# Transformer layer: gated FFNs around block-softmax and stick-breaking attention branches

A Trainium2 kernel in Tile, and a series of changes to it. Each change is traced through the code, then its result is given.

The kernel streams 376 weight tiles of 128 x 512 through `Weights`, which splits each one on ScalarE and VectorE into a high and a low float32r part; `mm3` multiplies three of the four part products on TensorE into PSUM. A first gated FFN updates the residual `h`, two attention branches with sigmoid gates are merged and projected, a second FFN follows, and a final RMS norm is stored. Every `unit` issues three matmuls, calls `weave.tick()` and pumps the weight stream, so generators such as `inv_rms`, `transpose_hidden`, `turn` and the two `lane` tasks are issued between the matmuls. Tiles share slots by tag (`acc`, `y` and `pr` in PSUM, `big`, `f`, `r`, `tok` and `raw` in SBUF). A value must be written earlier in the code than it is read, and a slot must be released by work that does not stand behind the write waiting for it.

## The kernel

This version passes the check below.

~~~python
from contextlib import ExitStack
import concourse.bass as bass
import concourse.tile as tile
from concourse import mybir
from concourse.masks import make_identity
from concourse._compat import with_exitstack
F32 = mybir.dt.float32
F32R = mybir.dt.float32r
BF16 = mybir.dt.bfloat16
I32 = mybir.dt.int32
AF = mybir.ActivationFunctionType
ALU = mybir.AluOpType
AX = mybir.AxisListType
PSUM = bass.MemoryType.PSUM
P = 128
T = 256
D = 1024
FF = 2816
KD = D // P
FB = FF // 256
KF = FF // P
HD = 64
NH = 8
EPS = 1e-6
NEG = -1e30
CH = 2
N_TILES = 376
W_IN = FB * KD + 2 * KF
W_BR = W_IN + 10 * KD
W_OUT = W_BR + 16
W_FFN2 = W_OUT + 2 * KD
TAIL = 4
WB = 10
AHEAD = 7
INV_FREQ = [
    float.fromhex(s)
    for s in (
        "0x1.0p+0", "0x1.8d275ep-3", "0x1.34119p-5", "0x1.ddee9cp-8",
        "0x1.72ba44p-10", "0x1.1f91fp-12", "0x1.be2188p-15", "0x1.5a0f4ep-17",
    )
]
def _inv_two_pi_pieces(n):
    from fractions import Fraction
    rest = 1 / Fraction(
        "6.283185307179586476925286766559005768394338798750211641949889184615632812572417997256"
    )
    out = []
    for _ in range(n):
        e = 0
        while rest * Fraction(2) ** e < 2048:
            e += 1
        piece = Fraction(int(rest * Fraction(2) ** e)) / Fraction(2) ** e
        out.append(float(piece))
        rest -= piece
    return out
TURNS = _inv_two_pi_pieces(5)
TWO_PI = 6.2831850
class Weave:
    def __init__(self):
        self.now = 0
        self.tasks = []
    def add(self, gen, delay=0, long=False):
        self.tasks.append([self.now + delay, gen, long])
    def _step(self, task):
        try:
            d = next(task[1])
        except StopIteration:
            self.tasks.remove(task)
            return True
        task[0] = self.now + max(d, 1)
        return d > 0
    def tick(self):
        self.now += 1
        for task in sorted(self.tasks, key=lambda task: task[2]):
            if task[0] <= self.now and self._step(task):
                return
    def flush(self, long=False):
        while any(long or not task[2] for task in self.tasks):
            self.now += 1
            for task in list(self.tasks):
                if long or not task[2]:
                    self._step(task)
class Weights:
    def __init__(self, nc, pool, stream, gain, bufs, ahead):
        self.nc, self.pool, self.stream, self.gain = nc, pool, stream, gain
        self.bufs, self.ahead = bufs, ahead
        self.loaded = self.ready = self.freed = self.at = 0
        self.raw, self.parts = {}, {}
    def load(self, n):
        while self.loaded < min(n, N_TILES // CH):
            c = self.loaded
            raw = self.pool.tile([P, CH * 512], F32, name=f"raw{c}", tag="raw", bufs=3)
            for j in range(CH if c < 4 else 1):
                s = slice(j * 512, (j + 1) * 512) if c < 4 else slice(0, CH * 512)
                self.nc.sync.dma_start(raw[:, s], self.stream[c, :, s])
            self.raw[c] = raw
            self.loaded += 1
    def split(self):
        i = self.ready
        self.load(i // CH + 1)
        raw = self.raw[i // CH][:, i % CH * 512:i % CH * 512 + 512]
        hi = self.pool.tile([P, 512], F32R, name=f"wh{i}", tag="wh", bufs=self.bufs)
        lo = self.pool.tile([P, 512], F32R, name=f"wl{i}", tag="wl", bufs=self.bufs)
        g = self.gain(i)
        if g is None:
            self.nc.scalar.copy(hi, raw)
            self.nc.vector.tensor_sub(lo, raw, hi.bitcast(F32))
        else:
            self.nc.scalar.activation(hi, raw, AF.Copy, scale=g)
            self.nc.vector.scalar_tensor_tensor(lo, raw, g, hi.bitcast(F32), op0=ALU.mult, op1=ALU.subtract)
        self.parts[i] = hi, lo
        self.ready += 1
        if i % CH == CH - 1:
            del self.raw[i // CH]
            self.load(i // CH + 1 + 3)
    def pump(self):
        if self.ready < min(self.freed + self.bufs, self.at + self.ahead, N_TILES):
            self.split()
    def get(self, i):
        self.at = max(self.at, i)
        while self.ready <= i:
            assert self.ready < self.freed + self.bufs
            self.split()
        return self.parts[i]
    def done(self, i):
        assert i == self.freed
        self.freed += 1
        del self.parts[i]
@with_exitstack
def hybrid_layer_kernel(ctx, tc, x, pos, gains, g_final, bgate, wstream, out):
    nc = tc.nc
    ctx.enter_context(tc.manual_schedule())
    consts = ctx.enter_context(tc.tile_pool(name="consts", bufs=1))
    wpool = ctx.enter_context(tc.tile_pool(name="wpool", bufs=1))
    work = ctx.enter_context(tc.tile_pool(name="work", bufs=1))
    psum = ctx.enter_context(tc.tile_pool(name="psum", bufs=1, space=PSUM))
    def acc_bank(nm):
        return psum.tile([P, 512], F32, name=nm, tag="acc", bufs=3)
    def y_bank(nm):
        return psum.tile([P, 512], F32, name=nm, tag="y", bufs=1)
    def two_banks(nm):
        return psum.tile([P, 1024], F32, name=nm, tag="pr", bufs=2)
    def big(nm, dt=F32R):
        return work.tile([P, 1024], dt, name=nm, tag="big", bufs=24)
    def wide(nm, w=768):
        return work.tile([P, w], F32, name=nm, tag="f", bufs=4)
    def wide_r(nm):
        return work.tile([P, 768], F32R, name=nm, tag="r", bufs=4)
    def row512(nm):
        return work.tile([P, 512], F32, name=nm, tag="tok", bufs=4)
    h = [consts.tile([P, D], F32, name=f"h{t}") for t in range(2)]
    gk = consts.tile([P, 3 * KD], F32, name="gk")
    posi = consts.tile([P, 2], I32, name="posi")
    def gain(i):
        for n, (lo, hi) in enumerate(((0, FB * KD), (W_IN, W_BR), (W_FFN2, W_FFN2 + FB * KD))):
            if lo <= i < hi:
                k = n * KD + (i - lo) % KD
                return gk[:, k:k + 1]
        return None
    W = Weights(nc, wpool, wstream, gain, WB, AHEAD)
    def load_x(t, c):
        s = slice(c * 512, c * 512 + 512)
        nc.sync.dma_start(h[t][:, s], x[t * P:(t + 1) * P, s])
    load_x(0, 0)
    nc.sync.dma_start(gk, gains)
    load_x(0, 1)
    W.load(2)
    load_x(1, 0)
    W.load(3)
    load_x(1, 1)
    nc.sync.dma_start(posi, pos)
    nc.scalar.preload_act_table_set("silu_and_others")
    zeros = consts.tile([P, 512], BF16, name="zeros")
    nc.vector.memset(zeros, 0.0)
    ident = consts.tile([P, P], F32, name="ident")
    make_identity(nc, ident)
    identb = consts.tile([P, P], BF16, name="identb")
    nc.gpsimd.tensor_copy(identb, ident)
    mask_a = consts.tile([P, 2, P], BF16, name="mask_a")
    nc.gpsimd.memset(mask_a, 0.0)
    mask_b = consts.tile([P, 2, P], BF16, name="mask_b")
    nc.gpsimd.memset(mask_b, 0.0)
    for j in range(2):
        nc.gpsimd.affine_select(out=mask_a[:, j, :], in_=mask_a[:, j, :], compare_op=ALU.is_ge, fill=NEG,
                                base=0, pattern=[[-1, P]], channel_multiplier=1)
        nc.gpsimd.affine_select(out=mask_b[:, j, :], in_=mask_b[:, j, :], compare_op=ALU.is_gt, fill=NEG,
                                base=0, pattern=[[1, P]], channel_multiplier=-1)
    ones_f = wide("ones_f", 256)
    nc.gpsimd.memset(ones_f, -1.0)
    nc.gpsimd.affine_select(out=ones_f[:, 0:P], in_=ones_f[:, 0:P], compare_op=ALU.is_ge, fill=0.0,
                            base=0, pattern=[[-1, P]], channel_multiplier=1)
    sums = consts.tile([P, 2 * P], F32R, name="sums")
    nc.gpsimd.tensor_copy(sums, ones_f)
    tri, ones = sums[:, 0:P], sums[:, P:2 * P]
    warm = y_bank("warm")
    def keep_warm(n):
        for _ in range(n):
            nc.tensor.matmul(warm, zeros[:, 0:P], zeros, start=True, stop=True)
    weave = Weave()
    def mm3(o, ah, al, w, first, last):
        wh, wl = w
        nc.tensor.matmul(o, ah, wh, start=first, stop=False)
        nc.tensor.matmul(o, ah, wl, start=False, stop=False)
        nc.tensor.matmul(o, al, wh, start=False, stop=last)
    def unit(o, a, w, first, last):
        mm3(o, a[0], a[1], w, first, last)
        weave.tick()
        W.pump()
    def split(dst_h, dst_l, src, hi_engine=None):
        (hi_engine or nc.scalar.copy)(dst_h, src)
        nc.vector.tensor_sub(dst_l, src, dst_h.bitcast(F32))
    def square(t, ms, cols):
        junk = work.tile([P, D], BF16, name=f"sq_{ms.name}", tag="junk", bufs=1)
        nc.scalar.activation(junk[:, cols], h[t][:, cols], AF.Square, scale=1.0 / 32.0, accum_out=ms)
    def inv_rms(t, nm, r):
        v = consts.tile([P, 4], F32, name=f"v_{nm}{t}")
        m, e = v[:, 0:1], v[:, 1:2]
        square(t, m, slice(0, D))
        yield 4
        nc.vector.tensor_scalar(m, m, EPS, None, op0=ALU.add)
        nc.vector.tensor_scalar(r.bitcast(I32), m.bitcast(I32), -0.5, 1597463007.0, op0=ALU.mult, op1=ALU.add)
        for _ in range(3):
            nc.gpsimd.tensor_mul(e, r, r)
            nc.gpsimd.tensor_mul(e, e, m)
            nc.gpsimd.tensor_scalar(e, e, -0.5, 1.5, op0=ALU.mult, op1=ALU.add)
            nc.gpsimd.tensor_mul(r, r, e)
    class Normed:
        def __init__(self, t, nm):
            self.t, self.nm = t, nm
            self.parts = big(f"{nm}h{t}"), big(f"{nm}l{t}")
            self.r = consts.tile([P, 1], F32, name=f"r_{nm}{t}")
            self.tp = two_banks(f"tp_{nm}{t}")
        def half(self, c, src=None):
            s = slice(c * 512, c * 512 + 512)
            src = h[self.t][:, s] if src is None else src
            for k in range(4):
                nc.tensor.transpose(self.tp[:, c * 512 + k * P:c * 512 + (k + 1) * P], src[:, k * P:(k + 1) * P], ident)
            split(self.parts[0][:, s], self.parts[1][:, s], self.tp[:, s])
        def rms(self, delay=0):
            weave.add(inv_rms(self.t, self.nm, self.r), delay)
        def blk(self, k):
            return [q[:, k * P:(k + 1) * P] for q in self.parts]
    def lagged(n, lag):
        for k in range(n + lag):
            if k < n:
                yield 0, k
            if k >= lag:
                yield 1, k - lag
    def ffn(base, xn, nm, on_half, last=False):
        hts = []
        def hidden(b, banks):
            def evac(t):
                sh = wide(f"sh_{nm}{b}_{t}", 512)
                nc.scalar.activation(sh[:, 0:256], banks[t][:, 0:256], AF.Silu, scale=xn[t].r)
                nc.vector.scalar_tensor_tensor(sh[:, 256:512], banks[t][:, 256:512], xn[t].r, sh[:, 0:256],
                                               op0=ALU.mult, op1=ALU.mult)
                return sh
            return evac
        def transpose_hidden(b, shs):
            tp = two_banks(f"htp_{nm}{b}")
            for j in range(2):
                for t in range(2):
                    nc.tensor.transpose(tp[:, j * 256 + t * P:j * 256 + (t + 1) * P],
                                        shs[t][:, 256 + j * P:256 + (j + 1) * P], ident)
            s = slice(b % 2 * 512, b % 2 * 512 + 512)
            split(hts[b // 2][0][:, s], hts[b // 2][1][:, s], tp[:, 0:512])
            return
            yield
        for b in range(FB):
            if b % 2 == 0:
                hts.append((big(f"hth_{nm}{b}"), big(f"htl_{nm}{b}")))
            banks = {}
            evac = hidden(b, banks)
            shs = [None, None]
            for t, k in lagged(KD, KD if b == 0 else 2):
                if k == 0:
                    banks[t] = acc_bank(f"gu_{nm}{b}_{t}")
                i = base + b * KD + k
                unit(banks[t], xn[t].blk(k), W.get(i), k == 0, k == KD - 1)
                if t == 1:
                    W.done(i)
                if k == KD - 1:
                    shs[t] = evac(t)
            weave.add(transpose_hidden(b, shs), 4)
        base += FB * KD
        banks = {}
        def out_bank(t, c):
            if (t, c) not in banks:
                if (t, c) != (1, 1):
                    banks[t, c] = acc_bank(f"dn_{nm}{t}{c}")
                else:
                    banks[t, c] = two_banks(f"dn_{nm}{t}{c}") if last else y_bank(f"dn_{nm}{t}{c}")
            return banks[t, c]
        def down(t, c, k, i, piece=None):
            o = k % 4 * 256 + t * P
            ht = [q[:, o:o + P] for q in hts[k // 4]]
            w = W.get(i)
            bank = out_bank(t, c)
            if (t, c) == (1, 1) and last:
                for j in range(2) if piece is None else (piece,):
                    mm3(bank[:, j * 512:j * 512 + 256], *ht, [q[:, j * 256:j * 256 + 256] for q in w], k == 0, k == KF - 1)
                weave.tick()
                W.pump()
            else:
                unit(bank, ht, w, k == 0, k == KF - 1)
        def residual(t, c, piece=None):
            if piece is None:
                ps, s = banks[t, c][:, 0:512], slice(c * 512, c * 512 + 512)
            else:
                ps = banks[t, c][:, piece * 512:piece * 512 + 256]
                s = slice(c * 512 + piece * 256, c * 512 + piece * 256 + 256)
            nc.vector.scalar_tensor_tensor(h[t][:, s], ps, 0.5, h[t][:, s], op0=ALU.mult, op1=ALU.add)
        head = KF - TAIL
        for k in range(head):
            for c in range(2):
                for t in range(2):
                    down(t, c, k, base + 2 * k + c)
                W.done(base + 2 * k + c)
        weave.flush()
        for t in range(2):
            for c in range(2):
                pieces = (0, 1) if last and (t, c) == (1, 1) else (None,)
                for piece in pieces:
                    for k in range(head, KF):
                        i = base + 2 * head + c * TAIL + k - head
                        down(t, c, k, i, piece)
                        if t == 1 and piece in (None, 1):
                            W.done(i)
                    residual(t, c, piece)
                    on_half(t, c, piece)
    xn = [Normed(t, "x") for t in range(2)]
    keep_warm(7)
    xn[0].half(0)
    W.split()
    xn[0].half(1)
    keep_warm(6)
    W.split()
    xn[0].rms(1)
    def start_t1():
        for c in range(2):
            xn[1].half(c)
            yield 2
        xn[1].rms(1)
    weave.add(start_t1(), 3)
    cos = consts.tile([P, 2, 16], F32, name="cos")
    sin = consts.tile([P, 2, 16], F32, name="sin")
    def rope_tables():
        g = nc.vector
        pf = consts.tile([P, 2], F32, name="pf")
        g.tensor_copy(pf, posi)
        ang = consts.tile([P, 8, 2], F32, name="ang")
        for i in range(8):
            g.tensor_scalar(ang[:, i, :], pf, INV_FREQ[i], None, op0=ALU.mult)
        yield 1
        ang2 = ang.rearrange("p i t -> p (i t)")
        ah = consts.tile([P, 16], F32R, name="ah")
        g.tensor_copy(ah, ang2)
        parts = consts.tile([P, 2, 16], F32, name="aparts")
        yield 1
        g.tensor_copy(parts[:, 0, :], ah.bitcast(F32))
        g.tensor_sub(parts[:, 1, :], ang2, ah.bitcast(F32))
        parts2 = parts.rearrange("p a b -> p (a b)")
        pr = consts.tile([P, 5, 32], F32, name="pr")
        yield 1
        for i, c in enumerate(TURNS):
            g.tensor_scalar(pr[:, i, :], parts2, c, None, op0=ALU.mult)
        pr2 = pr.rearrange("p a b -> p (a b)")
        rnd = consts.tile([P, 160], F32, name="rnd")
        yield 1
        for magic in (1.5 * 2.0 ** 34, 1.5 * 2.0 ** 23):
            g.tensor_scalar(rnd, pr2, magic, -magic, op0=ALU.add, op1=ALU.add)
            yield 1
            g.tensor_sub(pr2, pr2, rnd)
            yield 1
        f = consts.tile([P, 2, 16], F32, name="turns")
        f2 = f.rearrange("p a b -> p (a b)")
        g.tensor_add(f2, pr[:, 4, :], pr[:, 3, :])
        for i in (2, 1, 0):
            yield 1
            g.tensor_add(f2, f2, pr[:, i, :])
        sc = consts.tile([P, 2, 16], F32, name="sc_turns")
        yield 1
        g.tensor_add(sc[:, 0, :], f[:, 1, :], f[:, 0, :])
        yield 1
        g.tensor_scalar(sc[:, 1, :], sc[:, 0, :], 0.25, None, op0=ALU.add)
        sc2 = sc.rearrange("p a b -> p (a b)")
        magic = 1.5 * 2.0 ** 23
        yield 1
        g.tensor_scalar(rnd[:, 0:32], sc2, magic, -magic, op0=ALU.add, op1=ALU.add)
        yield 1
        g.tensor_sub(sc2, sc2, rnd[:, 0:32])
        trig = consts.tile([P, 2, 8, 2], F32, name="trig")
        yield 2
        nc.scalar.activation(trig.rearrange("p a i t -> p (a i t)"), sc2, AF.Sin, scale=TWO_PI)
        yield 2
        for t in range(2):
            for half in range(2):
                s = slice(half * 8, half * 8 + 8)
                g.tensor_copy(cos[:, t, s], trig[:, 1, :, t])
                g.tensor_scalar(sin[:, t, s], trig[:, 0, :, t], 1.0 if half else -1.0, None, op0=ALU.mult)
    weave.add(rope_tables(), 30)
    un = [None, None]
    def next_norm(dst, nm):
        def on_half(t, c, piece=None):
            def go():
                if dst[t] is None:
                    dst[t] = Normed(t, nm)
                dst[t].half(c)
                if c == 1:
                    dst[t].rms(1)
                return
                yield
            weave.add(go(), 2)
        return on_half
    ffn(0, xn, "f1", next_norm(un, "u"))
    nc.scalar.preload_act_table_set("natural_log_exp_and_others")
    rq = [consts.tile([P, 1], F32, name=f"rq{t}") for t in range(2)]
    def project(bi, evac):
        banks = {}
        for t, k in lagged(KD, KD if bi == 0 else 2):
            if k == 0:
                banks[t] = acc_bank(f"in{bi}_{t}")
                if bi == 0 and t == 1:
                    weave.flush()
            i = W_IN + bi * KD + k
            unit(banks[t], un[t].blk(k), W.get(i), k == 0, k == KD - 1)
            if t == 1:
                W.done(i)
            if k == KD - 1:
                evac(t, banks[t])
    def rotate(dst, t):
        d3 = dst.rearrange("p (h d) -> p h d", d=HD)
        t1 = work.tile([P, NH, 16], F32, name=f"t1_{dst.name}", tag="rot1", bufs=2)
        t2 = work.tile([P, NH, 16], F32, name=f"t2_{dst.name}", tag="rot2", bufs=2)
        g = nc.gpsimd
        g.tensor_mul(t1, d3[:, :, 0:16], cos[:, t, :].unsqueeze(1).to_broadcast([P, NH, 16]))
        g.tensor_mul(t2[:, :, 0:8], d3[:, :, 8:16], sin[:, t, 0:8].unsqueeze(1).to_broadcast([P, NH, 8]))
        g.tensor_mul(t2[:, :, 8:16], d3[:, :, 0:8], sin[:, t, 8:16].unsqueeze(1).to_broadcast([P, NH, 8]))
        g.tensor_add(d3[:, :, 0:16], t1, t2)
    def heads(b0, nm, res, rotary, diagonal):
        for j, which in enumerate("qk"):
            src = {}
            def evac(t, ps, j=j, which=which, src=src):
                dst = row512(f"{which}{nm}{t}")
                if j == 0:
                    if nm == "a":
                        nc.gpsimd.tensor_scalar(rq[t], un[t].r, 0.125, None, op0=ALU.mult)
                    nc.scalar.activation(dst, ps, AF.Copy, scale=rq[t])
                else:
                    nc.scalar.activation(dst, ps, AF.Copy, scale=un[t].r)
                if rotary:
                    rotate(dst, t)
                src[t] = dst
            def turn(which=which, src=src):
                tp = two_banks(f"{which}tp{nm}")
                for pr in range(4):
                    for t in range(2):
                        nc.tensor.transpose(tp[:, pr * 256 + t * P:pr * 256 + (t + 1) * P], src[t][:, pr * P:(pr + 1) * P], ident)
                if which != diagonal:
                    parts = big(f"{which}Th{nm}"), big(f"{which}Tl{nm}")
                    for c in range(2):
                        s = slice(c * 512, c * 512 + 512)
                        split(parts[0][:, s], parts[1][:, s], tp[:, s])
                    res[which] = [[q[:, pr * 256:(pr + 1) * 256] for q in parts] for pr in range(4)]
                else:
                    tp4 = tp.rearrange("p (c t) -> p c t", t=256)
                    for c in range(2):
                        for j in range(2):
                            rows = slice(j * HD, j * HD + HD)
                            dst = [q[rows].rearrange("p (c j t) -> p c j t", c=2, j=2)[:, :, j, :] for q in res["bd"][c]]
                            split(dst[0], dst[1], tp4[rows, c * 2:c * 2 + 2, :])
                    res[which] = [[q[:, pr % 2 * 512:pr % 2 * 512 + 512] for q in res["bd"][pr // 2]] for pr in range(4)]
                return
                yield
            if which == diagonal:
                res["bd"] = [(big(f"bdh{nm}{c}"), big(f"bdl{nm}{c}")) for c in range(2)]
                for c in range(2):
                    for q in res["bd"][c]:
                        for half in range(2):
                            q5 = q[half * HD:(half + 1) * HD].rearrange("p (c j t) -> p c j t", c=2, j=2)
                            nc.gpsimd.memset(q5[:, :, 1 - half, :].bitcast(F32), 0.0)
            project(b0 + j, evac)
            weave.add(turn(), 4)
        vs = big(f"vh{nm}"), big(f"vl{nm}")
        def evac_v(t, ps):
            s = slice(t * 512, t * 512 + 512)
            nc.scalar.activation(vs[0][:, s], ps, AF.Copy, scale=un[t].r)
            nc.vector.scalar_tensor_tensor(vs[1][:, s], ps, un[t].r, vs[0][:, s].bitcast(F32),
                                           op0=ALU.mult, op1=ALU.subtract)
            if t == 1:
                res["v"] = [[q[:, s * 512:(s + 1) * 512] for q in vs] for s in range(2)]
        project(b0 + 2, evac_v)
    def pass3(o, a, b, first, last):
        for i, (p, q) in enumerate(((0, 0), (0, 1), (1, 0))):
            nc.tensor.matmul(o, a[p], b[q], start=first and i == 0, stop=last and i == 2, skip_group_check=True)
    def two(ap, w):
        return ap.rearrange("p (j w) -> p j w", w=w)
    def values(pr, v, w0, w1, y, nm):
        ps = y_bank(f"y_{nm}{pr}")
        ps2 = two(ps, 256)
        pc = slice(pr * P, pr * P + P)
        pass3(ps2, [q[:, pc] for q in v[0]], w0, True, False)
        pass3(ps2[:, :, 128:256], [q[:, pc] for q in v[1]], w1, False, True)
        cs = slice(pr * 256, pr * 256 + 256)
        for j in range(2):
            rows = slice(j * HD, j * HD + HD)
            split(y[0][rows, cs], y[1][rows, cs], ps[rows, j * 256:j * 256 + 256])
    def moba_pair(pr, a, y):
        while "q" not in a or "k" not in a:
            yield 0
        q, k = a["q"][pr], a["k"][pr]
        S = two_banks(f"S{pr}")
        pass3(S[:, 0:512], [e[:, 128:256] for e in q], k, True, False)
        nc.tensor.matmul(two(S[:, 0:512], 256)[:, :, 128:256], identb, mask_a, start=False, stop=True, skip_group_check=True)
        pass3(two(S[:, 512:768], 128), [e[:, 0:128] for e in q], [two(e, 256)[:, :, 0:128] for e in k], True, False)
        nc.tensor.matmul(two(S[:, 512:768], 128), identb, mask_a, start=False, stop=True, skip_group_check=True)
        st = consts.tile([P, 12], F32, name=f"st{pr}")
        nc.vector.reduce_max(st[:, 0:2], two(S[:, 0:512], 256), axis=AX.X, negate=True)
        nc.vector.reduce_max(st[:, 2:4], two(S[:, 512:768], 128), axis=AX.X, negate=True)
        p = wide(f"p{pr}")
        pieces = [slice(0, 256), slice(256, 512), slice(512, 640), slice(640, 768)]
        for i, s in enumerate(pieces):
            nc.scalar.activation(p[:, s], S[:, s], AF.Exp, bias=st[:, i:i + 1], accum_out=st[:, 4 + i:5 + i])
        yield 4
        nc.vector.reciprocal(st[:, 8:12], st[:, 4:8])
        for i, s in enumerate(pieces):
            nc.vector.tensor_scalar(p[:, s], p[:, s], st[:, 8 + i:9 + i], None, op0=ALU.mult)
        yield 4
        tp = two_banks(f"ptp{pr}")
        for i, o in enumerate((512, 0, 128, 640, 256, 384)):
            nc.tensor.transpose(tp[:, i * P:(i + 1) * P], p[:, o:o + P], ident)
        ph, pl = wide_r(f"ph{pr}"), wide_r(f"pl{pr}")
        split(ph, pl, tp[:, 0:768])
        yield 4
        while "v" not in a:
            yield 0
        w = [two(e, 384) for e in (ph, pl)]
        values(pr, a["v"], [e[:, :, 0:256] for e in w], [e[:, :, 256:384] for e in w], y, "a")
    def stick_pair(pr, b, y):
        while "q" not in b or "k" not in b:
            yield 0
        q, k = b["q"][pr], b["k"][pr]
        z = two_banks(f"z{pr}")
        z0, z1 = two(z[:, 0:512], 256), two(z[:, 512:768], 128)
        pass3(z[:, 0:512], [e[:, 0:128] for e in k], q, True, False)
        nc.tensor.matmul(z0[:, :, 0:128], identb, mask_b, start=False, stop=False, skip_group_check=True)
        pass3(z1, [e[:, 128:256] for e in k], [two(e, 256)[:, :, 128:256] for e in q], True, False)
        nc.tensor.matmul(z1, identb, mask_b, start=False, stop=False, skip_group_check=True)
        zz = z[:, 0:768]
        e = wide(f"e{pr}")
        nc.scalar.activation(e, zz, AF.Abs)
        nc.scalar.activation(e, e, AF.Exp, scale=-1.0)
        nc.scalar.activation(e, e, AF.Ln, bias=1.0)
        yield 5
        sp = wide(f"sp{pr}")
        nc.vector.scalar_tensor_tensor(sp, zz, 0.0, e, op0=ALU.max, op1=ALU.add)
        sh, sl = wide_r(f"sh{pr}"), wide_r(f"sl{pr}")
        split(sh, sl, sp, nc.vector.tensor_copy)
        yield 4
        for i, s in enumerate((sh, sl)):
            s1 = two(s[:, 512:768], 128)
            nc.tensor.matmul(z[:, 0:512], tri, s[:, 0:512], start=False, stop=False, skip_group_check=True)
            nc.tensor.matmul(z1, tri, s1, start=False, stop=i == 1, skip_group_check=True)
            nc.tensor.matmul(z0[:, :, 128:256], ones, s1, start=False, stop=i == 1, skip_group_check=True)
        w = wide(f"w{pr}")
        nc.scalar.activation(w, zz, AF.Exp)
        yield 4
        wh, wl = wide_r(f"wwh{pr}"), wide_r(f"wwl{pr}")
        split(wh, wl, w, nc.vector.tensor_copy)
        yield 4
        while "v" not in b:
            yield 0
        values(pr, b["v"], [two(e[:, 0:512], 256) for e in (wh, wl)], [two(e[:, 512:768], 128) for e in (wh, wl)], y, "b")
    a, b, ys = {}, {}, {}
    def lane(j):
        for pr in (j, j + 2):
            if "a" not in ys:
                ys["a"] = big("yah"), big("yal")
            yield from moba_pair(pr, a, ys["a"])
            yield 1
        for pr in (j, j + 2):
            if "b" not in ys:
                ys["b"] = big("ybh"), big("ybl")
            yield from stick_pair(pr, b, ys["b"])
            yield 1
    weave.add(lane(0), 36, long=True)
    weave.add(lane(1), 42, long=True)
    heads(0, "a", a, True, "k")
    heads(3, "b", b, False, "q")
    gates = {}
    for gi in range(4):
        bg = work.tile([P, 512], F32, name=f"bg{gi}", tag="bg", bufs=2)
        src = bgate[gi * 512:(gi + 1) * 512]
        nc.gpsimd.dma_start(bg, bass.AP(tensor=src.tensor, offset=src.offset, ap=[[0, P], [1, 512]]))
        def evac_g(t, ps, gi=gi, bg=bg):
            if gi % 2 == 0:
                gates[gi // 2, t] = big(f"gate{gi}_{t}", F32)
            g = gates[gi // 2, t][:, gi % 2 * 512:gi % 2 * 512 + 512]
            nc.vector.scalar_tensor_tensor(g, ps, un[t].r, bg, op0=ALU.mult, op1=ALU.add)
        project(6 + gi, evac_g)
    merged = {(t, c): row512(f"m{t}{c}") for t in range(2) for c in range(2)}
    def yk(y, k, t):
        return [q[:, k * 256 + t * P:k * 256 + (t + 1) * P] for q in y]
    def gate_half(br, t, c):
        return gates[br, t][:, c * 512:c * 512 + 512]
    for c in range(2):
        banks = {}
        for t, k in lagged(4, 2):
            if k == 0:
                banks[t] = acc_bank(f"ba{t}{c}")
            i = W_BR + c * 4 + k
            unit(banks[t], yk(ys["a"], k, t), W.get(i), k == 0, k == 3)
            if t == 1:
                W.done(i)
        if c == 0:
            weave.flush(long=True)
            for br in range(2):
                for t in range(2):
                    nc.scalar.activation(gates[br, t], gates[br, t], AF.Sigmoid)
        for t in range(2):
            nc.vector.tensor_mul(merged[t, c], banks[t], gate_half(0, t, c))
    mn = [None, None]
    def merge(t, c, ps):
        mb = wide(f"mb{t}{c}", 512)
        nc.vector.tensor_mul(mb, ps, gate_half(1, t, c))
        nc.vector.tensor_add(merged[t, c], merged[t, c], mb)
        def go():
            if mn[t] is None:
                mn[t] = Normed(t, "m")
            mn[t].half(c, merged[t, c])
            return
            yield
        weave.add(go(), 3)
    for t in range(2):
        for c in range(2):
            ps = acc_bank(f"bb{t}{c}")
            for k in range(4):
                i = W_BR + 8 + c * 4 + k
                unit(ps, yk(ys["b"], k, t), W.get(i), k == 0, k == 3)
                if t == 1:
                    W.done(i)
            merge(t, c, ps)
    zn = [None, None]
    on_half = next_norm(zn, "z")
    for c in range(2):
        s = slice(c * 512, c * 512 + 512)
        for t in range(2):
            if (t, c) == (1, 0):
                weave.flush()
            ps = acc_bank(f"wo{t}{c}")
            for k in range(KD):
                i = W_OUT + c * KD + k
                unit(ps, mn[t].blk(k), W.get(i), k == 0, k == KD - 1)
                if t == 1:
                    W.done(i)
            nc.vector.tensor_add(h[t][:, s], ps, h[t][:, s])
            on_half(t, c)
    gB = big("gB", F32)
    nc.gpsimd.dma_start(gB, bass.AP(tensor=g_final.tensor, offset=g_final.offset, ap=[[0, P], [1, D]]))
    fin = {}
    def finish(t, c, piece):
        if c == 0:
            fin[t] = (consts.tile([P, 8], F32, name=f"fin{t}"), [])
            if t == 0:
                nc.scalar.preload_act_table_set("natural_log_exp_and_others")
        st, done = fin[t]
        cols = slice(c * 512, c * 512 + 512) if piece is None else slice(c * 512 + piece * 256, c * 512 + piece * 256 + 256)
        n = len(done)
        square(t, st[:, n:n + 1], cols)
        nc.vector.tensor_mul(h[t][:, cols], h[t][:, cols], gB[:, cols])
        done.append(cols)
        part, m, e, r = st[:, 4:5], st[:, 5:6], st[:, 6:7], st[:, 7:8]
        if n == 0:
            nc.vector.tensor_scalar(part, st[:, 0:1], EPS, None, op0=ALU.add)
        if cols.stop < D:
            if n > 0:
                nc.vector.tensor_add(part, part, st[:, n:n + 1])
            return
        nc.scalar.activation(r, st[:, n:n + 1], AF.Ln, bias=part)
        nc.scalar.activation(r, r, AF.Exp, scale=-0.5)
        nc.vector.tensor_add(m, part, st[:, n:n + 1])
        nc.vector.scalar_tensor_tensor(e, r, m, r, op0=ALU.mult, op1=ALU.mult)
        nc.vector.tensor_scalar(e, e, -0.5, 1.5, op0=ALU.mult, op1=ALU.add)
        nc.vector.tensor_mul(r, r, e)
        rows = slice(t * P, (t + 1) * P)
        o = [row512(f"o{t}{i}") for i in range(2)]
        nc.vector.tensor_scalar(o[0], h[t][:, 0:512], r, None, op0=ALU.mult)
        nc.scalar.activation(o[1], h[t][:, 512:1024], AF.Copy, scale=r)
        nc.sync.dma_start(out[rows, 0:512], o[0])
        nc.scalar.dma_start(out[rows, 512:1024], o[1])
    ffn(W_FFN2, zn, "f2", finish, last=True)
def kernel(**inputs):
    import numpy as np
    import concourse.bacc as bacc
    from concourse.bass_utils import run_bass_kernel_spmd
    a = {k: np.asarray(v) for k, v in inputs.items()}
    def tiles(w, c0, c1):
        return [w[k * P:(k + 1) * P, c0:c1] for k in range(w.shape[0] // P)]
    def ffn_tiles(n):
        g, u, d = a[f"ffn{n}_w_gate"][0], a[f"ffn{n}_w_up"][0], a[f"ffn{n}_w_down"][0]
        res = []
        for b in range(FB):
            c0, c1 = b * 256, (b + 1) * 256
            res += [np.concatenate(z, axis=1) for z in zip(tiles(g, c0, c1), tiles(u, c0, c1))]
        halves = [tiles(d, 0, 512), tiles(d, 512, 1024)]
        for k in range(KF - TAIL):
            res += [halves[0][k], halves[1][k]]
        return res + halves[0][KF - TAIL:] + halves[1][KF - TAIL:]
    st = ffn_tiles(1)
    for b in range(10):
        st += tiles(a["w_in"][0], b * 512, (b + 1) * 512)
    wa, wb, wo = (a[n][0] for n in ("w_branch_moba", "w_branch_sb", "w_out"))
    for w in (wa, wb, wo):
        st += tiles(w, 0, 512) + tiles(w, 512, 1024)
    st += ffn_tiles(2)
    assert len(st) == N_TILES
    stream = np.ascontiguousarray(
        np.stack(st).reshape(N_TILES // CH, CH, P, 512).transpose(0, 2, 1, 3).reshape(N_TILES // CH, P, CH * 512))
    gains = np.ascontiguousarray(
        np.concatenate([a[n][0].reshape(KD, P) for n in ("ffn1_norm", "mix_norm", "ffn2_norm")]).T)
    arrays = {
        "x": np.ascontiguousarray(a["x"][0]),
        "pos": np.ascontiguousarray(a["positions"][0].reshape(2, P).T),
        "gains": gains,
        "g_final": np.ascontiguousarray(a["final_norm"]),
        "bgate": np.ascontiguousarray(a["b_gate"][0]),
        "wstream": stream,
    }
    nc = bacc.Bacc("TRN2", target_bir_lowering=False, num_devices=1)
    aps = {n: nc.dram_tensor(f"in_{n}", v.shape, mybir.dt.from_np(v.dtype), kind="ExternalInput").ap()
           for n, v in arrays.items()}
    out = nc.dram_tensor("out_0", (T, D), F32, kind="ExternalOutput").ap()
    with tile.TileContext(nc) as tc:
        hybrid_layer_kernel(tc, *aps.values(), out)
    r = run_bass_kernel_spmd(nc, [{f"in_{n}": v for n, v in arrays.items()}], core_ids=[0])
    return r.results[0]["out_0"].reshape(1, T, D)
~~~

## The check

Each version is built for the chip and then run in the instruction-level simulator with its race detector on. The run must end, and the outputs must be finite and agree with the reference within bounds. A version can fail by a data race (a PSUM bank conflict among them), a semaphore race, a deadlock, NaN or inf, wrong values, a read of memory that it has not written, or a refusal by the build. The simulator fills memory that was never written with NaN and refuses most reads of bytes that still belong to an earlier tile. Tile gives a tile its slot at its first write; tiles of one tag take their slots in the order in which the code first writes them, while other ready work may be reordered; a deadlock over slots is found when the kernel is built.

## Change 1, to the kernel above

~~~diff
--- before.py
+++ after.py
@@ -81,7 +81,8 @@
                 if long or not task[2]:
                     self._step(task)
 class Weights:
-    def __init__(self, nc, pool, stream, gain, bufs, ahead):
+    def __init__(self, nc, pool, early, stream, gain, bufs, ahead):
+        self.early = early
         self.nc, self.pool, self.stream, self.gain = nc, pool, stream, gain
         self.bufs, self.ahead = bufs, ahead
         self.loaded = self.ready = self.freed = self.at = 0
@@ -89,7 +90,7 @@
     def load(self, n):
         while self.loaded < min(n, N_TILES // CH):
             c = self.loaded
-            raw = self.pool.tile([P, CH * 512], F32, name=f"raw{c}", tag="raw", bufs=3)
+            raw = self.early(f"raw{c}") if c < 6 else self.pool.tile([P, CH * 512], F32, name=f"raw{c}", tag="raw", bufs=3)
             for j in range(CH if c < 4 else 1):
                 s = slice(j * 512, (j + 1) * 512) if c < 4 else slice(0, CH * 512)
                 self.nc.sync.dma_start(raw[:, s], self.stream[c, :, s])
@@ -157,7 +158,7 @@
                 k = n * KD + (i - lo) % KD
                 return gk[:, k:k + 1]
         return None
-    W = Weights(nc, wpool, wstream, gain, WB, AHEAD)
+    W = Weights(nc, wpool, lambda nm: big(nm, F32), wstream, gain, WB, AHEAD)
     def load_x(t, c):
         s = slice(c * 512, c * 512 + 512)
         nc.sync.dma_start(h[t][:, s], x[t * P:(t + 1) * P, s])
~~~

The first six weight chunks now take their raw tiles from the `big` tag of `work`, and later chunks still come from `raw`. Two things are to be checked: whether the 24 `big` slots serve these six tiles, `xn`, `hts` and `un` with no first write waiting on work queued behind it, and whether `split` reads each `raw` chunk from the tile its DMAs filled.

`early` is `lambda nm: big(nm, F32)`, and `big` gives `[P, 1024]` tiles, the size of `CH * 512`. The `big` tiles written before the tail of the first `ffn` are raw0 to raw5 (6), the `xn` parts (4) and six `hts` pairs (12): 22 of 24 slots, so none of them waits even if nothing is released. `un` adds four. Two fit in the remaining slots and two need a release. The last readers of raw0 to raw5 are the splits of weights 0 to 11, and weight 11 belongs to b = 1 of eleven blocks, while `un` is first written after a tail `residual`. The wait points backwards.

`load` records the tile it filled with `self.raw[c] = raw`, and `split` slices `self.raw[i // CH]` at `i % CH * 512`, so both kinds of tile are found under the same key. The `raw` tag now starts at chunk 6. Its fourth tile, chunk 9, is loaded by `self.load(i // CH + 1 + 3)` after split 13, which is the last read of chunk 6.

Verdict: it passes the check.

Result: the version passed the check.

## Change 2, to the kernel above

~~~diff
--- before.py
+++ after.py
@@ -476,9 +476,9 @@
                 res["bd"] = [(big(f"bdh{nm}{c}"), big(f"bdl{nm}{c}")) for c in range(2)]
                 for c in range(2):
                     for q in res["bd"][c]:
-                        for half in range(2):
-                            q5 = q[half * HD:(half + 1) * HD].rearrange("p (c j t) -> p c j t", c=2, j=2)
-                            nc.gpsimd.memset(q5[:, :, 1 - half, :].bitcast(F32), 0.0)
+                        for j in range(2):
+                            q5 = q[j * HD:(j + 1) * HD].rearrange("p (c j t) -> p c j t", c=2, j=2)
+                            nc.gpsimd.memset(q5[:, :, 1 - j, :].bitcast(F32), 0.0)
             project(b0 + j, evac)
             weave.add(turn(), 4)
         vs = big(f"vh{nm}"), big(f"vl{nm}")
~~~

The loop that zeroes the unused half of each `res["bd"]` tile now names its variable `j` instead of `half`. Two things are to be checked: whether the memsets clear exactly the blocks that `turn` leaves unwritten, and whether `project(b0 + j, evac)` receives the block index of the current `which` in both calls of `heads`.

In `turn`, rows of half j receive block `[:, :, j, :]` of each `res["bd"]` tile. The memsets take rows `q[j * HD:(j + 1) * HD]` and block `1 - j` for j = 0 and 1. Together they cover all four quarters, so the zeroing is right.

The same `j` belongs to `for j, which in enumerate("qk")`, and the inner loop leaves it at 1. In `heads(0, "a", a, True, "k")` the diagonal is "k", where j is 1 already. In `heads(3, "b", b, False, "q")` it is "q": `project(b0 + j, evac)` asks for block 4 where block 3 is due.

`freed` stands at `W_IN` + 24, and `bufs` is 10, so `ready` may reach `W_IN` + 34. With lag 2 the first two units have t = 0 and use weights `W_IN` + 32 and + 33; `pump` brings `ready` to `W_IN` + 34. The third, again t = 0, asks for `W_IN` + 34, and `assert self.ready < self.freed + self.bufs` compares two equal numbers. `assert i == self.freed` in `done` would fail as well, but the first t = 1 unit comes one unit later.

Verdict: the build refuses it.

Result: the version was refused by the build.

~~~text
AssertionError: 
  line 589, in hybrid_layer_kernel: heads(3, "b", b, False, "q")
  line 482, in heads: project(b0 + j, evac)
  line 426, in project: unit(banks[t], un[t].blk(k), W.get(i), k == 0, k == KD - 1)
  line 122, in get: assert self.ready < self.freed + self.bufs
~~~

## Change 3, on top of change 1

~~~diff
--- before.py
+++ after.py
@@ -165,10 +165,11 @@
     load_x(0, 0)
     nc.sync.dma_start(gk, gains)
     load_x(0, 1)
-    W.load(2)
+    W.load(3)
     load_x(1, 0)
-    W.load(3)
+    W.load(4)
     load_x(1, 1)
+    W.load(6)
     nc.sync.dma_start(posi, pos)
     nc.scalar.preload_act_table_set("silu_and_others")
     zeros = consts.tile([P, 512], BF16, name="zeros")
@@ -230,13 +231,13 @@
             self.t, self.nm = t, nm
             self.parts = big(f"{nm}h{t}"), big(f"{nm}l{t}")
             self.r = consts.tile([P, 1], F32, name=f"r_{nm}{t}")
-            self.tp = two_banks(f"tp_{nm}{t}")
         def half(self, c, src=None):
             s = slice(c * 512, c * 512 + 512)
             src = h[self.t][:, s] if src is None else src
+            tp = two_banks(f"tp_{self.nm}{self.t}{c}")[:, 0:512]
             for k in range(4):
-                nc.tensor.transpose(self.tp[:, c * 512 + k * P:c * 512 + (k + 1) * P], src[:, k * P:(k + 1) * P], ident)
-            split(self.parts[0][:, s], self.parts[1][:, s], self.tp[:, s])
+                nc.tensor.transpose(tp[:, k * P:(k + 1) * P], src[:, k * P:(k + 1) * P], ident)
+            return lambda: split(self.parts[0][:, s], self.parts[1][:, s], tp)
         def rms(self, delay=0):
             weave.add(inv_rms(self.t, self.nm, self.r), delay)
         def blk(self, k):
@@ -282,7 +283,7 @@
                     W.done(i)
                 if k == KD - 1:
                     shs[t] = evac(t)
-            weave.add(transpose_hidden(b, shs), 4)
+            weave.add(transpose_hidden(b, shs), 6)
         base += FB * KD
         banks = {}
         def out_bank(t, c):
@@ -290,7 +291,9 @@
                 if (t, c) != (1, 1):
                     banks[t, c] = acc_bank(f"dn_{nm}{t}{c}")
                 else:
-                    banks[t, c] = two_banks(f"dn_{nm}{t}{c}") if last else y_bank(f"dn_{nm}{t}{c}")
+                    banks[t, c] = y_bank(f"dn_{nm}{t}{c}")
+                    if last:
+                        banks[t, c] = banks[t, c], two_banks(f"dn_{nm}{t}{c}b")
             return banks[t, c]
         def down(t, c, k, i, piece=None):
             o = k % 4 * 256 + t * P
@@ -299,7 +302,7 @@
             bank = out_bank(t, c)
             if (t, c) == (1, 1) and last:
                 for j in range(2) if piece is None else (piece,):
-                    mm3(bank[:, j * 512:j * 512 + 256], *ht, [q[:, j * 256:j * 256 + 256] for q in w], k == 0, k == KF - 1)
+                    mm3(bank[j][:, 0:256], *ht, [q[:, j * 256:j * 256 + 256] for q in w], k == 0, k == KF - 1)
                 weave.tick()
                 W.pump()
             else:
@@ -308,7 +311,7 @@
             if piece is None:
                 ps, s = banks[t, c][:, 0:512], slice(c * 512, c * 512 + 512)
             else:
-                ps = banks[t, c][:, piece * 512:piece * 512 + 256]
+                ps = banks[t, c][piece][:, 0:256]
                 s = slice(c * 512 + piece * 256, c * 512 + piece * 256 + 256)
             nc.vector.scalar_tensor_tensor(h[t][:, s], ps, 0.5, h[t][:, s], op0=ALU.mult, op1=ALU.add)
         head = KF - TAIL
@@ -330,18 +333,20 @@
                     residual(t, c, piece)
                     on_half(t, c, piece)
     xn = [Normed(t, "x") for t in range(2)]
-    keep_warm(7)
-    xn[0].half(0)
+    keep_warm(5)
+    xn[0].half(0)()
     W.split()
-    xn[0].half(1)
+    half1 = xn[0].half(1)
     keep_warm(6)
-    W.split()
-    xn[0].rms(1)
+    for _ in range(3):
+        W.split()
+    half1()
+    xn[0].rms(2)
     def start_t1():
         for c in range(2):
-            xn[1].half(c)
+            xn[1].half(c)()
             yield 2
-        xn[1].rms(1)
+        xn[1].rms(4)
     weave.add(start_t1(), 3)
     cos = consts.tile([P, 2, 16], F32, name="cos")
     sin = consts.tile([P, 2, 16], F32, name="sin")
@@ -406,7 +411,7 @@
             def go():
                 if dst[t] is None:
                     dst[t] = Normed(t, nm)
-                dst[t].half(c)
+                dst[t].half(c)()
                 if c == 1:
                     dst[t].rms(1)
                 return
@@ -628,7 +633,7 @@
         def go():
             if mn[t] is None:
                 mn[t] = Normed(t, "m")
-            mn[t].half(c, merged[t, c])
+            mn[t].half(c, merged[t, c])()
             return
             yield
         weave.add(go(), 3)
~~~

More weights load and split early, `Normed.half` takes a PSUM tile per half and returns its split as a callable, the final down bank becomes a `y`/`pr` pair, and delays move. Two things are to be checked: whether `inv_rms` writes each `xn[t].r` before the first `evac(t)` reads it, and whether the `y` and `pr` slots are free for `banks[1, 1]` without a circular wait.

Each unit calls `weave.tick()` once, and block 0 runs eight t = 0 units before eight t = 1 units, so `evac(0)` follows tick 8 and `evac(1)` tick 16. `xn[0].rms(2)` steps `square` at tick 2 and, after `yield 4`, writes `r` at tick 6. `start_t1` steps at 3, 5 and 7; its `xn[1].rms(4)` starts at 11 and writes `r` at 15. Both writes stand ahead of their reads, and both halves of `xn[1]` are issued by tick 5.

In the last `ffn`, `banks[1, 1]` is first written by the fourth `down` call. The one `y` slot was last held by a `values` tile, whose splits were issued no later than `weave.flush(long=True)`. One `pr` slot then stays with the pair until its last `residual`. The only other `pr` tile in that span is `transpose_hidden` of b = 10, which takes the second slot and is split in its own step; `finish` takes none. The pair lies in two banks, so each `start` clears only its own sums, and no wait points forward.

Verdict: it passes the check.

Result: the version passed the check.

## Change 4, on top of change 3

~~~diff
--- before.py
+++ after.py
@@ -31,6 +31,10 @@
 W_FFN2 = W_OUT + 2 * KD
 TAIL = 4
 WB = 10
+D_HIDDEN, D_HIDDEN0, D_TURN, D_READY, D_NORM, D_MERGE = 6, 10, 8, 7, 4, 5
+D_LANE = 9
+D_MOBA = (5, 5, 7)
+D_STICK = (7, 6, 6, 6)
 AHEAD = 7
 INV_FREQ = [
     float.fromhex(s)
@@ -72,7 +76,7 @@
     def tick(self):
         self.now += 1
         for task in sorted(self.tasks, key=lambda task: task[2]):
-            if task[0] <= self.now and self._step(task):
+            if task[0] <= self.now and self._step(task) and task[2]:
                 return
     def flush(self, long=False):
         while any(long or not task[2] for task in self.tasks):
@@ -218,7 +222,7 @@
         v = consts.tile([P, 4], F32, name=f"v_{nm}{t}")
         m, e = v[:, 0:1], v[:, 1:2]
         square(t, m, slice(0, D))
-        yield 4
+        yield 3
         nc.vector.tensor_scalar(m, m, EPS, None, op0=ALU.add)
         nc.vector.tensor_scalar(r.bitcast(I32), m.bitcast(I32), -0.5, 1597463007.0, op0=ALU.mult, op1=ALU.add)
         for _ in range(3):
@@ -283,7 +287,7 @@
                     W.done(i)
                 if k == KD - 1:
                     shs[t] = evac(t)
-            weave.add(transpose_hidden(b, shs), 6)
+            weave.add(transpose_hidden(b, shs), D_HIDDEN if b else D_HIDDEN0)
         base += FB * KD
         banks = {}
         def out_bank(t, c):
@@ -416,7 +420,7 @@
                     dst[t].rms(1)
                 return
                 yield
-            weave.add(go(), 2)
+            weave.add(go(), D_NORM)
         return on_half
     ffn(0, xn, "f1", next_norm(un, "u"))
     nc.scalar.preload_act_table_set("natural_log_exp_and_others")
@@ -467,7 +471,7 @@
                     for c in range(2):
                         s = slice(c * 512, c * 512 + 512)
                         split(parts[0][:, s], parts[1][:, s], tp[:, s])
-                    res[which] = [[q[:, pr * 256:(pr + 1) * 256] for q in parts] for pr in range(4)]
+                    ready = [[q[:, pr * 256:(pr + 1) * 256] for q in parts] for pr in range(4)]
                 else:
                     tp4 = tp.rearrange("p (c t) -> p c t", t=256)
                     for c in range(2):
@@ -475,9 +479,9 @@
                             rows = slice(j * HD, j * HD + HD)
                             dst = [q[rows].rearrange("p (c j t) -> p c j t", c=2, j=2)[:, :, j, :] for q in res["bd"][c]]
                             split(dst[0], dst[1], tp4[rows, c * 2:c * 2 + 2, :])
-                    res[which] = [[q[:, pr % 2 * 512:pr % 2 * 512 + 512] for q in res["bd"][pr // 2]] for pr in range(4)]
-                return
-                yield
+                    ready = [[q[:, pr % 2 * 512:pr % 2 * 512 + 512] for q in res["bd"][pr // 2]] for pr in range(4)]
+                yield D_READY
+                res[which] = ready
             if which == diagonal:
                 res["bd"] = [(big(f"bdh{nm}{c}"), big(f"bdl{nm}{c}")) for c in range(2)]
                 for c in range(2):
@@ -537,7 +541,7 @@
             nc.tensor.transpose(tp[:, i * P:(i + 1) * P], p[:, o:o + P], ident)
         ph, pl = wide_r(f"ph{pr}"), wide_r(f"pl{pr}")
         split(ph, pl, tp[:, 0:768])
-        yield 4
+        yield D_MOBA[2]
         while "v" not in a:
             yield 0
         w = [two(e, 384) for e in (ph, pl)]
@@ -557,12 +561,12 @@
         nc.scalar.activation(e, zz, AF.Abs)
         nc.scalar.activation(e, e, AF.Exp, scale=-1.0)
         nc.scalar.activation(e, e, AF.Ln, bias=1.0)
-        yield 5
+        yield D_STICK[0]
         sp = wide(f"sp{pr}")
         nc.vector.scalar_tensor_tensor(sp, zz, 0.0, e, op0=ALU.max, op1=ALU.add)
         sh, sl = wide_r(f"sh{pr}"), wide_r(f"sl{pr}")
         split(sh, sl, sp, nc.vector.tensor_copy)
-        yield 4
+        yield D_STICK[1]
         for i, s in enumerate((sh, sl)):
             s1 = two(s[:, 512:768], 128)
             nc.tensor.matmul(z[:, 0:512], tri, s[:, 0:512], start=False, stop=False, skip_group_check=True)
@@ -570,15 +574,19 @@
             nc.tensor.matmul(z0[:, :, 128:256], ones, s1, start=False, stop=i == 1, skip_group_check=True)
         w = wide(f"w{pr}")
         nc.scalar.activation(w, zz, AF.Exp)
-        yield 4
+        yield D_STICK[2]
         wh, wl = wide_r(f"wwh{pr}"), wide_r(f"wwl{pr}")
         split(wh, wl, w, nc.vector.tensor_copy)
-        yield 4
+        yield D_STICK[3]
         while "v" not in b:
             yield 0
         values(pr, b["v"], [two(e[:, 0:512], 256) for e in (wh, wl)], [two(e[:, 512:768], 128) for e in (wh, wl)], y, "b")
     a, b, ys = {}, {}, {}
     def lane(j):
+        while "q" not in a or "k" not in a:
+            yield 0
+        if j:
+            yield D_LANE
         for pr in (j, j + 2):
             if "a" not in ys:
                 ys["a"] = big("yah"), big("yal")
@@ -636,7 +644,7 @@
             mn[t].half(c, merged[t, c])()
             return
             yield
-        weave.add(go(), 3)
+        weave.add(go(), D_MERGE)
     for t in range(2):
         for c in range(2):
             ps = acc_bank(f"bb{t}{c}")
~~~

Delays become constants, one tick may step every due short task, `turn` publishes `res[which]` after `D_READY`, and lanes wait for `a`, the second `D_LANE` longer. Two things are to be checked: whether all four `moba_pair` results are in `ys["a"]` before the `ba` units read them, and whether no other `pr` tile is first written while both slots hold a `z` awaiting its `tri` matmuls.

Count ticks from `weave.add(lane(0), 36, long=True)`: each `project` has 16 units, the `flush` in `project(0)` finds no short task left, and the `ba` units start at tick 161. `turn` for `a`'s k is added at 32, runs at 36 and publishes at 43. `lane(0)` writes S0 at 43, issues `values` at 58 after 4 + 4 + 7 ticks, writes S2 at 59 and issues its `values` at 74. `lane(1)` passes its wait at 44, yields 9, writes S1 at 53, and issues `values` at 68. S3 follows at 69 and its `values` at 84. All four pairs are in `ys["a"]` in code order well ahead of the reads.

The last `pr` tiles before z0 are ptp3 at 77 and the `turn` tile of `b`'s k at 84, each split in its own step. That `turn` publishes at 91, so z0 is written at 91 and z1 at 92, with `tri` matmuls at 104 and 105. z2 and z3 come at 117 and 119, with `tri` at 130 and 132. The next `pr` tiles belong to `mn`, after the `ba` units, so nothing asks for a third slot.

Verdict: it passes the check.

Result: the version passed the check.

## Change 5, on top of change 3

~~~diff
--- before.py
+++ after.py
@@ -31,6 +31,9 @@
 W_FFN2 = W_OUT + 2 * KD
 TAIL = 4
 WB = 10
+D_HIDDEN, D_HIDDEN0, D_TURN, D_READY, D_NORM, D_MERGE = 6, 10, 8, 7, 4, 5
+D_MOBA = (5, 5, 7)
+D_STICK = (7, 6, 6, 6)
 AHEAD = 7
 INV_FREQ = [
     float.fromhex(s)
@@ -72,7 +75,7 @@
     def tick(self):
         self.now += 1
         for task in sorted(self.tasks, key=lambda task: task[2]):
-            if task[0] <= self.now and self._step(task):
+            if task[0] <= self.now and self._step(task) and task[2]:
                 return
     def flush(self, long=False):
         while any(long or not task[2] for task in self.tasks):
@@ -218,7 +221,7 @@
         v = consts.tile([P, 4], F32, name=f"v_{nm}{t}")
         m, e = v[:, 0:1], v[:, 1:2]
         square(t, m, slice(0, D))
-        yield 4
+        yield 3
         nc.vector.tensor_scalar(m, m, EPS, None, op0=ALU.add)
         nc.vector.tensor_scalar(r.bitcast(I32), m.bitcast(I32), -0.5, 1597463007.0, op0=ALU.mult, op1=ALU.add)
         for _ in range(3):
@@ -283,7 +286,7 @@
                     W.done(i)
                 if k == KD - 1:
                     shs[t] = evac(t)
-            weave.add(transpose_hidden(b, shs), 6)
+            weave.add(transpose_hidden(b, shs), D_HIDDEN if b else D_HIDDEN0)
         base += FB * KD
         banks = {}
         def out_bank(t, c):
@@ -416,7 +419,7 @@
                     dst[t].rms(1)
                 return
                 yield
-            weave.add(go(), 2)
+            weave.add(go(), D_NORM)
         return on_half
     ffn(0, xn, "f1", next_norm(un, "u"))
     nc.scalar.preload_act_table_set("natural_log_exp_and_others")
@@ -467,7 +470,7 @@
                     for c in range(2):
                         s = slice(c * 512, c * 512 + 512)
                         split(parts[0][:, s], parts[1][:, s], tp[:, s])
-                    res[which] = [[q[:, pr * 256:(pr + 1) * 256] for q in parts] for pr in range(4)]
+                    ready = [[q[:, pr * 256:(pr + 1) * 256] for q in parts] for pr in range(4)]
                 else:
                     tp4 = tp.rearrange("p (c t) -> p c t", t=256)
                     for c in range(2):
@@ -475,9 +478,9 @@
                             rows = slice(j * HD, j * HD + HD)
                             dst = [q[rows].rearrange("p (c j t) -> p c j t", c=2, j=2)[:, :, j, :] for q in res["bd"][c]]
                             split(dst[0], dst[1], tp4[rows, c * 2:c * 2 + 2, :])
-                    res[which] = [[q[:, pr % 2 * 512:pr % 2 * 512 + 512] for q in res["bd"][pr // 2]] for pr in range(4)]
-                return
-                yield
+                    ready = [[q[:, pr % 2 * 512:pr % 2 * 512 + 512] for q in res["bd"][pr // 2]] for pr in range(4)]
+                yield D_READY
+                res[which] = ready
             if which == diagonal:
                 res["bd"] = [(big(f"bdh{nm}{c}"), big(f"bdl{nm}{c}")) for c in range(2)]
                 for c in range(2):
@@ -486,7 +489,7 @@
                             q5 = q[half * HD:(half + 1) * HD].rearrange("p (c j t) -> p c j t", c=2, j=2)
                             nc.gpsimd.memset(q5[:, :, 1 - half, :].bitcast(F32), 0.0)
             project(b0 + j, evac)
-            weave.add(turn(), 4)
+            weave.add(turn(), D_TURN)
         vs = big(f"vh{nm}"), big(f"vl{nm}")
         def evac_v(t, ps):
             s = slice(t * 512, t * 512 + 512)
@@ -527,17 +530,17 @@
         pieces = [slice(0, 256), slice(256, 512), slice(512, 640), slice(640, 768)]
         for i, s in enumerate(pieces):
             nc.scalar.activation(p[:, s], S[:, s], AF.Exp, bias=st[:, i:i + 1], accum_out=st[:, 4 + i:5 + i])
-        yield 4
+        yield D_MOBA[0]
         nc.vector.reciprocal(st[:, 8:12], st[:, 4:8])
         for i, s in enumerate(pieces):
             nc.vector.tensor_scalar(p[:, s], p[:, s], st[:, 8 + i:9 + i], None, op0=ALU.mult)
-        yield 4
+        yield D_MOBA[1]
         tp = two_banks(f"ptp{pr}")
         for i, o in enumerate((512, 0, 128, 640, 256, 384)):
             nc.tensor.transpose(tp[:, i * P:(i + 1) * P], p[:, o:o + P], ident)
         ph, pl = wide_r(f"ph{pr}"), wide_r(f"pl{pr}")
         split(ph, pl, tp[:, 0:768])
-        yield 4
+        yield D_MOBA[2]
         while "v" not in a:
             yield 0
         w = [two(e, 384) for e in (ph, pl)]
@@ -557,12 +560,12 @@
         nc.scalar.activation(e, zz, AF.Abs)
         nc.scalar.activation(e, e, AF.Exp, scale=-1.0)
         nc.scalar.activation(e, e, AF.Ln, bias=1.0)
-        yield 5
+        yield D_STICK[0]
         sp = wide(f"sp{pr}")
         nc.vector.scalar_tensor_tensor(sp, zz, 0.0, e, op0=ALU.max, op1=ALU.add)
         sh, sl = wide_r(f"sh{pr}"), wide_r(f"sl{pr}")
         split(sh, sl, sp, nc.vector.tensor_copy)
-        yield 4
+        yield D_STICK[1]
         for i, s in enumerate((sh, sl)):
             s1 = two(s[:, 512:768], 128)
             nc.tensor.matmul(z[:, 0:512], tri, s[:, 0:512], start=False, stop=False, skip_group_check=True)
@@ -570,10 +573,10 @@
             nc.tensor.matmul(z0[:, :, 128:256], ones, s1, start=False, stop=i == 1, skip_group_check=True)
         w = wide(f"w{pr}")
         nc.scalar.activation(w, zz, AF.Exp)
-        yield 4
+        yield D_STICK[2]
         wh, wl = wide_r(f"wwh{pr}"), wide_r(f"wwl{pr}")
         split(wh, wl, w, nc.vector.tensor_copy)
-        yield 4
+        yield D_STICK[3]
         while "v" not in b:
             yield 0
         values(pr, b["v"], [two(e[:, 0:512], 256) for e in (wh, wl)], [two(e[:, 512:768], 128) for e in (wh, wl)], y, "b")
@@ -636,7 +639,7 @@
             mn[t].half(c, merged[t, c])()
             return
             yield
-        weave.add(go(), 3)
+        weave.add(go(), D_MERGE)
     for t in range(2):
         for c in range(2):
             ps = acc_bank(f"bb{t}{c}")
~~~

Most Weave delays become longer named constants, one tick may step every due short task, and `turn` publishes `res[which]` `D_READY` ticks after its splits. Two things are to be checked: whether the `a` operands in `big` are released before the `gates` and `yb` tiles need their slots, and whether two live `z` tiles in `pr` never block a PE write queued ahead of their `tri` matmuls.

Count ticks from `weave.add(lane(0), 36, long=True)`, 16 per `project`. `big` tiles written from `un` on are `un` (4), `a`'s bd, q and v (8), `b`'s bd (4), `ya` (2), `b`'s k and v (4) and the first two `gates` tiles, written after ticks 109 and 112: exactly 24. `yb` is the 25th and 26th, first written by `values` at 120, and two more `gates` tiles follow in `project(8)`. `a`'s k is published at 47. S0 and S1 come at 47 and 48, S2 and S3 at 65 and 67, and the last read of `a`'s v is in `values` at 84. Eight slots are therefore released by work 36 ticks ahead of `yb`.

`turn` for `b`'s k runs at 88 and publishes at 95; ptp3 came at 77. z0 is written at 95 and z1 at 96, and 7 + 6 ticks later their `tri` matmuls stand at 108 and 109. z2 and z3 come at 121 and 123, `tri` at 134 and 136. No `turn`, `ptp` or `mn` tile of `pr` is first written in either span, so PE meets no full tag ahead of a `tri`.

Verdict: it passes the check.

Result: the version passed the check.

## Change 6, to the kernel above

~~~diff
--- before.py
+++ after.py
@@ -507,7 +507,7 @@
             split(y[0][rows, cs], y[1][rows, cs], ps[rows, j * 256:j * 256 + 256])
     def moba_pair(pr, a, y):
         while "q" not in a or "k" not in a:
-            yield 0
+            yield 1
         q, k = a["q"][pr], a["k"][pr]
         S = two_banks(f"S{pr}")
         pass3(S[:, 0:512], [e[:, 128:256] for e in q], k, True, False)
@@ -533,12 +533,12 @@
         split(ph, pl, tp[:, 0:768])
         yield 4
         while "v" not in a:
-            yield 0
+            yield 1
         w = [two(e, 384) for e in (ph, pl)]
         values(pr, a["v"], [e[:, :, 0:256] for e in w], [e[:, :, 256:384] for e in w], y, "a")
     def stick_pair(pr, b, y):
         while "q" not in b or "k" not in b:
-            yield 0
+            yield 1
         q, k = b["q"][pr], b["k"][pr]
         z = two_banks(f"z{pr}")
         z0, z1 = two(z[:, 0:512], 256), two(z[:, 512:768], 128)
@@ -569,7 +569,7 @@
         split(wh, wl, w, nc.vector.tensor_copy)
         yield 4
         while "v" not in b:
-            yield 0
+            yield 1
         values(pr, b["v"], [two(e[:, 0:512], 256) for e in (wh, wl)], [two(e[:, 512:768], 128) for e in (wh, wl)], y, "b")
     a, b, ys = {}, {}, {}
     def lane(j):
~~~

The four waiting loops in `moba_pair` and `stick_pair` yield 1 instead of 0, so a waiting lane's step now ends the tick. Two things are to be checked: whether the `turn` tasks still step while a lane waits for `q` and `k`, and whether `lane(1)` still finishes both its `moba_pair` runs before the `ba` units read `ys["a"]`.

`tick` sorts by `task[2]`, so a short task is tried before any lane. Count ticks from `weave.add(lane(0), 36, long=True)`, 16 per `project`. `turn` for `a`'s k is due at 36, steps first and ends that tick, so `lane(0)` starts at 37 with q and k present. In `stick_pair(0)` it waits from 63. The `turn` tasks of `b`, due at 68 and 84, are again tried first and take their ticks. Every `turn` steps on time.

`lane(1)` writes S1 at 42, issues `values` at 55, and writes S3 at 56; its step at 60 makes it due at 64. From 64 on the waiting `lane(0)`, added first, is due every tick, and its yield of 1 ends the tick, so `lane(1)` stands still. At 84 `b`'s k arrives; at 85 `lane(0)` writes z0 and sleeps 5 ticks. `lane(1)` issues ptp3 at 86, in the second `pr` slot, and `values` at 91. The `ba` units begin at tick 161, so `ys["a"]` is complete in code order before they read it.

Verdict: it passes the check.

Result: the version passed the check.

## Change 7, on top of change 3

~~~diff
--- before.py
+++ after.py
@@ -341,7 +341,7 @@
     for _ in range(3):
         W.split()
     half1()
-    xn[0].rms(2)
+    xn[0].rms(5)
     def start_t1():
         for c in range(2):
             xn[1].half(c)()
~~~

The delay before `inv_rms` starts for `xn[0]` grows from 2 to 5 ticks. Two things are to be checked: whether `xn[0].r` is written before `evac(0)` of the first hidden block reads it as a scale, and whether `start_t1`, sharing ticks with that task, issues both halves of `xn[1]` before the first `t == 1` unit reads them.

Each unit calls `weave.tick()` once, and block 0 runs eight t = 0 units first, so `evac(0)` is called right after tick 8. `xn[0].rms(5)` makes `inv_rms` due at tick 5. That step issues only `square`, and `yield 4` puts the next one at tick 9. The first write of `r`, the `tensor_scalar` into `r.bitcast(I32)`, is in that second step.

`start_t1` is due at 3 and issues `xn[1].half(0)` there. At 5 both tasks are due and the `inv_rms` task, added first, ends the tick, so `half(1)` moves to 6. The first t = 1 unit is the ninth, so this place holds.

After tick 8, `nc.scalar.activation(sh[:, 0:256], banks[t][:, 0:256], AF.Silu, scale=xn[t].r)` is issued with t = 0. No line ahead of it writes `xn[0].r`, so there is no producer it could wait for, and the write at tick 9 stands behind it. The scale is read from memory that was never written; a chip would scale by leftover bytes and compute wrong values.

Verdict: it reads memory that it has not written, or goes out of bounds.

Result: the version read memory that it had not written, or went out of bounds.

~~~text
RuntimeError: Attempt to read data for sbuf tensor r_x0_129 (id: 25) accessed memory that's uninitialized
~~~

## Change 8, on top of change 3

~~~diff
--- before.py
+++ after.py
@@ -31,6 +31,10 @@
 W_FFN2 = W_OUT + 2 * KD
 TAIL = 4
 WB = 10
+D_HIDDEN, D_HIDDEN0, D_TURN, D_READY, D_NORM, D_MERGE = 6, 10, 8, 7, 4, 5
+D_LANE = 9
+D_MOBA = (5, 5, 7)
+D_STICK = (7, 6, 6, 6)
 AHEAD = 7
 INV_FREQ = [
     float.fromhex(s)
@@ -72,7 +76,7 @@
     def tick(self):
         self.now += 1
         for task in sorted(self.tasks, key=lambda task: task[2]):
-            if task[0] <= self.now and self._step(task):
+            if task[0] <= self.now and self._step(task) and task[2]:
                 return
     def flush(self, long=False):
         while any(long or not task[2] for task in self.tasks):
@@ -218,7 +222,7 @@
         v = consts.tile([P, 4], F32, name=f"v_{nm}{t}")
         m, e = v[:, 0:1], v[:, 1:2]
         square(t, m, slice(0, D))
-        yield 4
+        yield 3
         nc.vector.tensor_scalar(m, m, EPS, None, op0=ALU.add)
         nc.vector.tensor_scalar(r.bitcast(I32), m.bitcast(I32), -0.5, 1597463007.0, op0=ALU.mult, op1=ALU.add)
         for _ in range(3):
@@ -283,7 +287,7 @@
                     W.done(i)
                 if k == KD - 1:
                     shs[t] = evac(t)
-            weave.add(transpose_hidden(b, shs), 6)
+            weave.add(transpose_hidden(b, shs), D_HIDDEN if b else D_HIDDEN0)
         base += FB * KD
         banks = {}
         def out_bank(t, c):
@@ -486,7 +490,7 @@
                             q5 = q[half * HD:(half + 1) * HD].rearrange("p (c j t) -> p c j t", c=2, j=2)
                             nc.gpsimd.memset(q5[:, :, 1 - half, :].bitcast(F32), 0.0)
             project(b0 + j, evac)
-            weave.add(turn(), 4)
+            weave.add(turn(), D_TURN)
         vs = big(f"vh{nm}"), big(f"vl{nm}")
         def evac_v(t, ps):
             s = slice(t * 512, t * 512 + 512)
@@ -527,17 +531,17 @@
         pieces = [slice(0, 256), slice(256, 512), slice(512, 640), slice(640, 768)]
         for i, s in enumerate(pieces):
             nc.scalar.activation(p[:, s], S[:, s], AF.Exp, bias=st[:, i:i + 1], accum_out=st[:, 4 + i:5 + i])
-        yield 4
+        yield D_MOBA[0]
         nc.vector.reciprocal(st[:, 8:12], st[:, 4:8])
         for i, s in enumerate(pieces):
             nc.vector.tensor_scalar(p[:, s], p[:, s], st[:, 8 + i:9 + i], None, op0=ALU.mult)
-        yield 4
+        yield D_MOBA[1]
         tp = two_banks(f"ptp{pr}")
         for i, o in enumerate((512, 0, 128, 640, 256, 384)):
             nc.tensor.transpose(tp[:, i * P:(i + 1) * P], p[:, o:o + P], ident)
         ph, pl = wide_r(f"ph{pr}"), wide_r(f"pl{pr}")
         split(ph, pl, tp[:, 0:768])
-        yield 4
+        yield D_MOBA[2]
         while "v" not in a:
             yield 0
         w = [two(e, 384) for e in (ph, pl)]
@@ -557,12 +561,12 @@
         nc.scalar.activation(e, zz, AF.Abs)
         nc.scalar.activation(e, e, AF.Exp, scale=-1.0)
         nc.scalar.activation(e, e, AF.Ln, bias=1.0)
-        yield 5
+        yield D_STICK[0]
         sp = wide(f"sp{pr}")
         nc.vector.scalar_tensor_tensor(sp, zz, 0.0, e, op0=ALU.max, op1=ALU.add)
         sh, sl = wide_r(f"sh{pr}"), wide_r(f"sl{pr}")
         split(sh, sl, sp, nc.vector.tensor_copy)
-        yield 4
+        yield D_STICK[1]
         for i, s in enumerate((sh, sl)):
             s1 = two(s[:, 512:768], 128)
             nc.tensor.matmul(z[:, 0:512], tri, s[:, 0:512], start=False, stop=False, skip_group_check=True)
@@ -570,15 +574,19 @@
             nc.tensor.matmul(z0[:, :, 128:256], ones, s1, start=False, stop=i == 1, skip_group_check=True)
         w = wide(f"w{pr}")
         nc.scalar.activation(w, zz, AF.Exp)
-        yield 4
+        yield D_STICK[2]
         wh, wl = wide_r(f"wwh{pr}"), wide_r(f"wwl{pr}")
         split(wh, wl, w, nc.vector.tensor_copy)
-        yield 4
+        yield D_STICK[3]
         while "v" not in b:
             yield 0
         values(pr, b["v"], [two(e[:, 0:512], 256) for e in (wh, wl)], [two(e[:, 512:768], 128) for e in (wh, wl)], y, "b")
     a, b, ys = {}, {}, {}
     def lane(j):
+        while "q" not in a or "k" not in a:
+            yield 0
+        if j:
+            yield D_LANE
         for pr in (j, j + 2):
             if "a" not in ys:
                 ys["a"] = big("yah"), big("yal")
@@ -636,7 +644,7 @@
             mn[t].half(c, merged[t, c])()
             return
             yield
-        weave.add(go(), 3)
+        weave.add(go(), D_MERGE)
     for t in range(2):
         for c in range(2):
             ps = acc_bank(f"bb{t}{c}")
~~~

Delays become named constants, one tick may step every due short task, and each lane first waits for `a`'s `q` and `k`, the second lane `D_LANE` longer. Two things are to be checked: whether both lanes complete their `moba_pair` work before the `ba` units read `ys["a"]`, and whether `pr` always has a slot for `turn` and `ptp` tiles while a `z` awaits its `tri` matmuls.

Count ticks from `weave.add(lane(0), 36, long=True)`, 16 per `project`; the `ba` units start at tick 161. `turn` for `a`'s k is added at 32 and publishes at 40. `lane(0)` writes S0 at 40, issues `values` at 57 after 5 + 5 + 7 ticks, writes S2 at 58 and issues its `values` at 75. `lane(1)`, due at 42, yields 9 and writes S1 at 51. Its `values` is due at 68, where a step of `lane(0)` ends the tick, so it runs at 69. S3 follows at 70, with steps at 76, 81 and 89. All four pairs are issued at least 72 ticks ahead of the first `ba` read.

ptp3 is written and split at 81. `turn` for `b`'s k runs at 88, sorted ahead of the lanes, so its `pr` tile is written and split before z0 in that tick. z1 follows at 90. The `tri` matmuls come at 101 and 103, with the last reads of z0 and z1. z2 and z3 follow at 114 and 116, with `tri` at 127 and 129. No other `pr` tile is first written until `mn`, after the `ba` units.

Verdict: it passes the check.

Result: the version passed the check.
